# A change to a kernel

A Trainium2 kernel in raw Bass. Each change is traced through the code before it is run; then its result is given, and at the end why.

## The inputs

From the reference program:

~~~python
D_MODEL = 1024
BATCH = 1
SEQ = 256
DEPTH = 2
CTX_LEN = 256
GRID_W = 64
N_MOD = 9
D_FF = 2816
NORM_EPS = 1e-6
RWKV_HEAD = 64
D_RWKV = 3 * D_MODEL // 4
RWKV_HEADS = D_RWKV // RWKV_HEAD
DECAY_RANK = 64
ICLR_RANK = 64
GATE_RANK = 128
DECAY_SCALE = 0.606531
GN_EPS = 64e-5
D_FOURIER = D_MODEL // 4
FOURIER_GROUPS = 4
FOURIER_GROUP = D_FOURIER // FOURIER_GROUPS
D_A_IN = 3 * D_RWKV + DECAY_RANK + ICLR_RANK + GATE_RANK
D_EVEN_IN = D_A_IN + D_FOURIER
D_MIX_EVEN = D_RWKV + D_FOURIER
D_CONV = 3 * D_MODEL // 4
CONV_WIDTH = 31
POOL_WIDTHS = (2, 4, 8, 16)
D_POOL = D_MODEL // 4
POOL_GROUP = D_POOL // len(POOL_WIDTHS)
D_ODD_IN = 2 * D_CONV + D_POOL
D_MIX_ODD = D_CONV + D_POOL
HEAD_DIM = 64
ATTN_GROUPS = ((128, 1), (512, 4), (2048, 16))
N_GROUPS = len(ATTN_GROUPS)
HEADS_PER_GROUP = 6
N_ATTN_HEADS = N_GROUPS * HEADS_PER_GROUP
ATTN_WIDTH = N_ATTN_HEADS * HEAD_DIM
ATTN_OUT_WIDTH = HEADS_PER_GROUP * HEAD_DIM
NUM_BUCKETS = 32
MAX_DISTANCE = 2048
def setup_inputs(seed=0):
    out = dict(first_inputs(seed))
    for name, value in second_inputs(seed + 1).items():
        if name != "x":
            out[name + "_2"] = value
    return out
def setup_inputs(seed=0):
    import zlib
    import numpy as np
    out = dict(_drawn_inputs(seed))
    spreads = {}
    factors = {'ctx': 3.959,
     'c_ctx': 5.756,
     'e_k_k': 7.526,
     'e_gn_w': 7.342,
     'e_gn_b': 28.0,
     'o_conv_b': 8.0,
     'o_cnorm_g': 6.131,
     'o_pool_scale': 4.365,
     'rel_bias_2': 8.0,
     'b_in_2': 8.0}
    for name, (base, spread) in spreads.items():
        noise = np.random.default_rng([zlib.crc32(name.encode()), seed]).standard_normal(out[name].shape)
        drawn = base * np.exp(spread * noise) if base else spread * noise
        out[name] = __import__('jax').numpy.asarray(drawn.astype(out[name].dtype))
    for name, factor in factors.items():
        out[name] = (out[name] * factor).astype(out[name].dtype)
    return out
~~~

## The kernel

This version passes the check below. Parts that the changes do not touch are left out, as marked.

~~~python
from contextlib import ExitStack, contextmanager
import numpy as np
import concourse.bass as bass
from concourse import mybir
F32 = mybir.dt.float32
ALU = mybir.AluOpType
ACT = mybir.ActivationFunctionType
AX_X = mybir.AxisListType.X
P = 128
D = 1024
KD = D // P
SEQ = 256
# ... lines 13 to 17 left out
DS = 0.606531
GN_EPS = 64e-5
CONVW = 31
POOLW = (2, 4, 8, 16)
LAT = SEQ // P
BOTH_TILES = range(6, 19)
HEADS = 6
# ... lines 25 to 28 left out
RING = 4
SLOT = 2048
DOWN_SLOT = 11 * P
STREAM = []
ADA_TILES = 72
# ... lines 34 to 36 left out
ADA_ORDER = tuple(range(KD, 2 * KD)) + tuple(range(KD)) + tuple(range(2 * KD, 2 * ADA_TILES))
# ... lines 38 to 44 left out
STREAM += [("e_in", 11, 1, "cols", "e_w_in", 0, 0), ("e_out", 4, 1, "cols", "e_w_out", 0, 0)]
STREAM += _seven("f2_0", "ffn2_w_gu", DFF, "ffn2_w_down", 0) + _seven("f1_1", "ffn1_w_gu", DFF, "ffn1_w_down", 1)
STREAM += [("o_in", 6, 1, "pair", "o_w_in", 0, RW), ("o_q", 1, 1, "cols", "o_w_in", 0, 2 * RW),
# ... lines 48 to 62 stand in the diff
def place_stages():
    table, slot, group = {}, 0, 0
    for name, slots, per_group, cut, matrix, layer, col in STREAM:
        st = Stage()
        st.slots, st.per_group, st.cut, st.matrix, st.layer, st.col = slots, per_group, cut, matrix, layer, col
        st.first, st.group = slot, group
        table[name] = st
        slot, group = slot + slots, group + slots // per_group
    return table
ST = place_stages()
VEC = {}
# ... lines 74 to 78 left out
    VEC[_name] = (_at, _n)
    _at += _n
NVEC = _at
# ... lines 82 to 85 left out
    def step(self, name):
        engine = name.split(".")[0]
        assert name not in self.found, name
        self.count[engine] = self.count.get(engine, 0) + 1
        self.found[name] = [self.count[engine], 0]
        if engine in self.open:
            self.open[engine].append(name)
        return self.sems[engine], 1
    def past(self, name, i=0):
        if self.known is None:
            return self.sems[name.split(".")[0]], 1
        at, per = self.known[name]
        return self.sems[name.split(".")[0]], (at + per * i if per else at)
# ... lines 99 to 113 left out
        self.pos = (st.first + j) % RING
        self.turn = (st.first + j) // RING + i
        g = j // st.per_group
        self.group = st.group + g + (RING // st.per_group) * i
        self.par = (st.group + g) % 2
# ... lines 119 to 122 left out
def program(nc, A, known):
    S = Steps(known)
    step, past = S.step, S.past
    with ExitStack() as ctx:
        def sb(name, *shape):
            return ctx.enter_context(nc.sbuf_tensor(name, [P, *shape], F32))
        def sem(name):
            return ctx.enter_context(nc.semaphore(name))
        ring = sb("ring", RING, SLOT)
        h = sb("h", 2, KD, SEQ)
        y = sb("y", 2, KD, SEQ)
        vec = sb("vec", NVEC)
        mod = sb("mod", 2, NMOD, KD, 2)
        gain = sb("gain", 2, 3, KD, 2)
        gate = sb("gate", 2, 3, KD, 2)
        ones = sb("ones", P)
# ... lines 139 to 144 stand in the diff
        ps = ctx.enter_context(nc.psum_tensor("ps", [P, 8, 512], F32))
        cursor = [0]
        def take(*shape):
            n = int(np.prod(shape))
            ap = arena[:, cursor[0]:cursor[0] + n]
            cursor[0] += n
            assert cursor[0] <= arena_floats, (cursor[0], shape)
            letters = "abcde"[:len(shape)]
            if len(shape) > 1:
                ap = ap.rearrange(f"p ({' '.join(letters)}) -> p {' '.join(letters)}",
                                  **dict(zip(letters[1:], shape[1:])))
            return ap
        def V(name, k=0, n=1):
            at = VEC[name][0]
            if isinstance(k, int):
                return vec[:, at + k:at + k + n]
            return vec[:, bass.ds(k + at, n)]
        for e in ("pe", "dve", "act", "pool"):
            S.sems[e] = sem(f"{e}_step")
        cond_in = sem("cond_in")
        ada_landed = [sem(f"ada{k}_landed") for k in range(ADA_RING)]
# ... lines 166 to 171 stand in the diff
        ups_in = sem("ups_in")
        pool_in = sem("pool_params_in")
        two_in = sem("block_two_params_in")
        bias_out = sem("bias_out")
        strips_in = sem("strips_in")
        brow_in = sem("brow_in")
        out_done = sem("out_done")
        def slots(eng, engine, name, peel=False):
            st = ST[name]
            full, rest = divmod(st.slots, RING)
# ... lines 182 to 198 left out
        def slots_flat(name):
            st = ST[name]
            for j in range(st.slots):
                s = Slot(st, 0, 0)
                s.i, s.l, s.n, s.key = 0, j, st.first + j, f"{name}_u{j}"
                s.pos, s.turn = (st.first + j) % RING, (st.first + j) // RING
                g = j // st.per_group
                s.group, s.par, s.item = st.group + g, (st.group + g) % 2, g
                s.opens, s.half = j % st.per_group == 0, j % st.per_group
                s.closes = s.half == st.per_group - 1
                yield s
# ... lines 210 to 213 left out
        def quarter(s, i, n=4):
            return ring[:, s.pos, 512 * i:512 * i + n * P]
        def summed_at(s, name):
            return 34 * SEVEN.index(name.rsplit("_", 1)[0]) + (22 if name.endswith("_down") else 0) + s.l + 1
        BEFORE = {"n1": "f1_0_down", "n2": "e_out", "n3": "f2_0_down", "n4": "f1_1_down", "n5": "o_out", "n6": "f2_1_down"}
        def updated(name, g):
# ... lines 220 to 225 stand in the diff
            return ST[name].group + 2
        z_a = take(20, 2 * SEQ)
# ... lines 228 to 244 left out
        cursor[0] = big_at
# ... lines 246 to 272 left out
        cursor[0] = 0
# ... lines 274 to 284 left out
        CONV_DVE = KR - CONV_PE
        cursor[0] = arena_floats - CONV_PE * CONVW * P
# ... lines 287 to 289 left out
        cursor[0] = KF * SEQ
# ... lines 291 to 295 left out
        cursor[0] = KF * 512
# ... lines 297 to 299 left out
        cursor[0] = 0
        qk_a = take(18, SEQ)
        v_a = take(2, 1280)
        qk_r = take(16, SEQ)
        v_r = take(2, 2048)
        g_r = take(16, SEQ)
        gates = take(16, SEQ)
        brow = take(1280 + 2048)
# ... lines 308 to 310 left out
        pt_sb = take(6, P)
        a_m, a_nm, a_l, a_rl = take(2), take(2), take(2), take(2)
        rot_a, rot_b = take(2, SEQ), take(2, SEQ)
        cursor[0] = scratch_at
        st_sb = take(2, SEQ)
# ... lines 316 to 321 stand in the diff
        def tile_of(s, m, n=SEQ):
            return ps[:, s.par, m * SEQ:(m + 1) * SEQ] if n == SEQ else ps[:, 2 * s.par + m, 0:n]
        def tiles_of(s):
            return ps[:, s.par, :].rearrange("p (m t) -> p m t", m=2)
        def seg2(bank, n=1):
            return ps[:, bank, :].rearrange("p (s t) -> p s t", s=2)
        dist_bias = pt_sb.rearrange("p a b -> p (a b)")[:, 0:512]
        strips = bass.AP(A["scratch"].tensor, 255, [[511, P], [P * 512, 18], [1, SEQ]])
        UNITS = 2 * KR
        LEVELS = 6
# ... lines 332 to 340 left out
        QT = [(hd, qt) for hd in range(HEADS) for qt in range(2)]
# ... lines 342 to 349 left out
        def landed_by(name, s):
            return 16 * (s.turn + 1)
# ... lines 352 to 459 left out
        def _(pe):
            mm = nc.tensor.matmul
            def linear(name, x, n, kts=KD, tiles=2, ready=None, behind=None):
                st = ST[name]
                for s in (slots_flat(name) if ready or behind else slots(pe, "pe", name)):
                    pe.wait_ge(landed[s.pos], landed_by(name, s))
                    if s.opens:
                        pe.wait_ge(psum_free, s.group + 1)
                    for m in range(tiles):
                        for k in range(kts):
                            if ready and s.l == 0 and m == 0:
                                pe.wait_ge(*past(ready(k)))
                            w = ring[:, s.pos, (k * tiles + m) * P:(k * tiles + m + 1) * P]
                            if n == SEQ:
                                out, rhs_ = tile_of(s, m), x(k + kts * s.half)
                            else:
                                out, rhs_ = seg2(2 * s.par + m), x(k + kts * s.half)
                            last = mm(out, w, rhs_, start=(k == 0 and s.opens), stop=(k == kts - 1 and s.closes))
                    last.then_inc(slots_used, 1)
                    if behind and s.closes:
                        behind(s.item)
            def linear_tok(name, x):
                for s in slots(pe, "pe", name):
                    pe.wait_ge(landed[s.pos], landed_by(name, s))
                    pe.wait_ge(psum_free, s.group + 1)
                    for tt in range(2):
                        for k in range(KD):
                            last = mm(tile_of(s, tt), x(k)[:, tt * P:(tt + 1) * P],
                                      ring[:, s.pos, k * 256:(k + 1) * 256], start=(k == 0), stop=(k == KD - 1))
                    last.then_inc(slots_used, 1)
# ... lines 490 to 896 left out
            seven("f2_1", y1, "n5", sums_behind("n6"))
            pe.wait_ge(two_in, 80)
            mm(ps[0:18, 5, :], sc_sb[0:32, 0, 512:530], sc_sb[0:32, 0, 0:512], start=True, stop=True) \
# ... lines 900 to 930 stand in the diff
                def weights_t(n):
                    qt = QT[n][1]
# ... lines 933 to 942 stand in the diff
                    hd, qt = QT[n]
                    pe.wait_ge(*past(f"act.pt{l}_{n}"))
                    if n == 0:
                        pe.wait_ge(psum_free, released(f"qk_r{l}"))
                    if n >= 2:
                        pe.wait_ge(*past(f"act.ya{l}_{n - 2}"))
                    nb = 3 * (qt + 1)
# ... lines 950 to 965 stand in the diff
                def ret_out(hd):
                    pe.wait_ge(*past(f"dve.st{l}_{hd}"))
                    if hd == 0:
                        pe.wait_ge(psum_free, released(f"g_r{l}"))
# ... lines 970 to 992 stand in the diff
                    if n_v is not None:
                        values(n_v)
                    if n_t is not None:
                        weights_t(n_t)
# ... lines 997 to 1003 stand in the diff
                    if h_o is not None:
# ... lines 1005 to 1019 left out
        def _(act):
# ... lines 1021 to 1026 left out
            def norm(name, segs, l, idx, final=False):
                act.wait_ge(*past(f"pe.{name}_sum"))
                f(rs[:, 0:segs], seg2(4)[:, 0:segs], ACT.Sqrt, bias=V("eps6"), scale=1.0 / D) \
                    .then_inc(*step(f"act.{name}_std"))
                for k in range(KD):
                    if name == "n0":
                        act.wait_ge(*past(f"dve.ada_sum{ada_sum_of(ADA_FIRST + k)}"))
                    act.wait_ge(*past(f"dve.{name}_y{k}"))
                    if final:
                        last = f(h[:, 0, k], y[:, 0, k], ACT.Copy)
                    else:
                        for sgm in range(segs):
                            last = f(y[:, sgm, k], y[:, sgm, k], ACT.Identity,
                                     bias=mod[:, l, 3 * idx, k, sgm:sgm + 1])
                    last.then_inc(*step(f"act.{name}_y{k}"))
# ... lines 1042 to 1232 left out
            for l in range(2):
                def soften(n):
                    qt = QT[n][1]
                    act.wait_ge(*past(f"dve.nm{l}_{n}"))
                    width = P * (qt + 1)
                    view = sc_sb[:, n % 2].rearrange("p (g t) -> p g t", g=3)[:, :, 0:width]
                    f(view, view, ACT.Exp, bias=a_nm[:, n % 2:n % 2 + 1], accum_out=a_l[:, n % 2:n % 2 + 1]) \
                        .then_inc(*step(f"act.e{l}_{n}"))
# ... lines 1241 to 1258 stand in the diff
                        values_copy(n_v)
                    if n_t is not None:
# ... lines 1261 to 1266 stand in the diff
                        if at < 8:
                            f(g_r[:, 2 * at:2 * at + 2], g_r[:, 2 * at:2 * at + 2], ACT.Silu).then_inc(*step(f"act.g_r{l}_{at}"))
                        else:
                            pair = gates[:, 2 * at - 16:2 * at - 14]
                            f(pair, pair, ACT.Sigmoid).then_inc(*step(f"act.gate{l}_{at - 8}"))
                    if h_o is not None:
# ... lines 1273 to 1286 stand in the diff
                        f(h[:, 0, 2 * g:2 * g + 2], y[:, 0, 2 * g:2 * g + 2], ACT.Square).then_inc(*step(f"act.{name}_sq{g}"))
                    act.wait_ge(*past(f"pe.{name}_var"))
                    f(rs[:, 0], ps[:, 5, 0:SEQ], ACT.Sqrt, bias=V("eps5"), scale=1.0 / D).then_inc(*step(f"act.{name}_std"))
                    for k in range(KD):
                        act.wait_ge(*past(f"dve.{name}_y{k}"))
# ... lines 1292 to 1297 left out
        def _(v):
            tt, ts, stt = nc.vector.tensor_tensor, nc.vector.tensor_scalar, nc.vector.scalar_tensor_tensor
            links = [0]
            def link(ins):
                links[0] += 1
# ... lines 1303 to 1309 stand in the diff
                for k in range(KD):
# ... lines 1311 to 1316 stand in the diff
                tt(w_sums[:, s.pos, 2, 0:n * P], quarter(s, 0, n), quarter(s, 2, n), ALU.subtract).then_inc(dve_summed, 1)
            def first_own_sums(name):
                for s, stage in seven_slots(name)[0:2]:
                    own_sum(s, stage)
            def input_sums(name, src):
                first, second = src[:, 0:4], src[:, 4:8]
# ... lines 1323 to 1414 left out
            def gated(l, which):
                def finish(item, tiles):
                    for m in (0, 1):
                        k = 2 * item + m
                        last = stt(h[:, 0, k], tiles[:, m], gate[:, l, which, k, 0:1], h[:, 0, k], ALU.mult, ALU.add)
                    last.then_inc(psum_free, 1)
                return finish
# ... lines 1422 to 1427 stand in the diff
            nc.vector.memset(rs[:], 0.0).then_inc(psum_free, 2)
# ... lines 1429 to 1432 left out
            def adaln(count):
                for n in range(ada_at[0], min(ada_at[0] + count, 2 * ADA_TILES)):
                    l, col = divmod(ADA_ORDER[n], ADA_TILES)
# ... lines 1436 to 1767 left out
            for m in range(2):
                last = ts(y[:, 0, 6 + m], ps[:, 7, m * SEQ:(m + 1) * SEQ], V("pool_scale", m), None, ALU.mult)
            last.then_inc(*step("dve.pool_y"))
# ... lines 1771 to 1802 stand in the diff
                        v.wait_ge(*past(f"pe.pt{l}_{n - 2}"))
                    stt(view, src, 0.125, bias, ALU.mult, ALU.add).then_inc(*step(f"dve.s{l}_{n}"))
# ... lines 1805 to 1817 left out
                def rotate(n):
# ... lines 1819 to 1821 left out
                    else:
                        v.wait_ge(psum_free, released(f"v_r{l}"))
# ... lines 1824 to 1827 left out
                    tt(pair[:, 0], rot_a[:, 0], rot_b[:, 1], ALU.subtract)
# ... lines 1829 to 1835 stand in the diff
                    if n_s is not None:
                        score(n_s)
# ... lines 1838 to 1865 stand in the diff
                        nc.vector.reciprocal(o_rs, o_rs).then_inc(*step(f"dve.ors{l}_{h_n}"))
                        v.wait_ge(*past(f"dve.ors{l}_{h_n}"))
                        tt(o_sb, o_sb, o_rs.unsqueeze(1).to_broadcast([P, 4, SEQ]), ALU.mult).then_inc(*step(f"dve.on{l}_{h_n}"))
                    if h_y is not None:
                        v.wait_ge(*past(f"dve.on{l}_{h_y}"))
                        v.wait_ge(*past(f"act.g_r{l}_{2 * h_y + 1}"))
# ... lines 1872 to 1883 stand in the diff
                    tt(y[:, 0, 2 * s.l:2 * s.l + 2], tiles_of(s),
                       gates[:, 2 * s.l:2 * s.l + 2], ALU.mult).then_inc(psum_free, 1)
                v.wait_ge(psum_free, released(f"rp{l}"))
                for s in slots(v, "dve", f"rp{l}"):
                    v.wait_ge(slots_used, s.n + 1)
# ... lines 1889 to 1904 left out
                def layer_norm(name, which):
                    v.wait_ge(*past(f"pe.{name}_mean"))
# ... lines 1907 to 1912 stand in the diff
                    for k in range(KD):
                        stt(h[:, 0, k], y[:, 0, k], V("ln", (4 * l + 2 * which) * KD + k), rs[:, 0], ALU.mult, ALU.mult) \
                            .then_inc(*step(f"dve.{name}_y{k}"))
                add_scaled(f"out{l}", 2, f"fx_{l}")
                v.wait_ge(psum_free, released(f"fx_{l}_gu"))
# ... lines 1918 to 1940 left out
    pair = np.stack([np.stack([s < t, s <= t]), np.stack([s > t, s >= t])]).astype(float)
    reset = np.broadcast_to((np.arange(P) > 0).astype(float), (P, 4, P))
    own = np.concatenate([levels[:, :, 0:64, 0:64], levels[:, :, 64:, 64:]], 2)
# ... lines 1944 to 1974 left out
def _layout(x):
    f = np.float32
    tiles = lambda a: np.ascontiguousarray(np.asarray(a, f).reshape(-1, P).T)
    twice = lambda a: np.repeat(tiles(a), 2, 1)
    b_feat, b_rows = [], []
    for l in range(2):
        b = np.asarray(x["b_in_2"][l], f)
        at = np.cumsum([0, 1152, 1152, 1152, 1024, 1024, 2048, 2048, 1024, 1024])
# ... lines 1983 to 1986 left out
    cols = np.asarray(x["ada_w"], f).transpose(0, 2, 1).reshape(2 * ADA_TILES, P, D)[list(ADA_ORDER)]
    arrays["ada_t"] = cols.reshape(ADA_PAIRS, 2, P, D).transpose(0, 2, 1, 3)
    arrays["cond"] = np.concatenate([np.asarray(x["c"][0], f), np.asarray(x["c_ctx"], f)])[None]
# ... lines 1990 to 1998 stand in the diff
            other = w[:, :, col:] if isinstance(col, int) else np.asarray(x[col][layer], f).reshape(KD, P, -1)
            two = np.stack([a[:, :, 0:P * n_slots].reshape(KD, P, n_slots, P) for a in (w, other)])
            laid = two.transpose(3, 2, 1, 0, 4)
        elif cut == "down":
            laid = w.reshape(2, 11, P, KD, P).transpose(3, 0, 2, 1, 4)
        elif cut == "quarters":
            other = w[:, :, col:] if isinstance(col, int) else np.asarray(x[col][layer], f).reshape(KD, P, -1)
            two = np.stack([a[:, :, 0:P * n_slots].reshape(2, 4, P, n_slots, P) for a in (w, other)])
            laid = two[:, :, :, :, [i // 2 + 11 * (i % 2) for i in range(n_slots)]].transpose(4, 3, 0, 1, 2, 5)
# ... lines 2008 to 2016 left out
    vec = np.zeros((P, NVEC), f)
    def put(name, a):
        at, n = VEC[name]
# ... lines 2020 to 2024 left out
    put("final_g", tiles(x["final_g"]))
# ... lines 2026 to 2035 left out
    both = np.stack([np.asarray(x["x"][0], f), np.asarray(x["ctx"][0], f)])
# ... lines 2037 to 2039 left out
        cols = slice(t * P, (t + 1) * P)
# ... lines 2041 to 2057 left out
    inputs = {k: np.asarray(v) for k, v in inputs.items()}
# ... lines 2059 to 2061 left out
    for _ in range(2):
# ... lines 2063 to 2067 left out
~~~

## The check

Each version is built for the chip and then run in the instruction-level simulator with its race detector on. The run must end, and the outputs must be finite and agree with the reference within bounds. A version can fail by a data race, a semaphore race, a deadlock, NaN or inf, wrong values, a read of memory that it has not written, or a refusal by the build. The simulator fills memory that was never written with NaN and refuses most reads of bytes that still belong to an earlier tile.

## Change 1, to the kernel above

~~~diff
--- before.py
+++ after.py
@@ -48,15 +48,15 @@
            ("o_out", 4, 1, "cols", "o_w_out", 0, 0)]
 STREAM += _seven("f2_1", "ffn2_w_gu", DFF, "ffn2_w_down", 1)
 for _l in range(2):
-    STREAM += [(f"qk_a{_l}", 9, 1, "cols", "w_in_2", _l, 0), (f"v_a{_l}", 5, 1, "cols", "w_in_2", _l, 2304),
-               (f"qk_r{_l}", 8, 1, "cols", "w_in_2", _l, 3456), (f"v_r{_l}", 8, 1, "cols", "w_in_2", _l, 5504),
-               (f"g_r{_l}", 8, 1, "cols", "w_in_2", _l, 7552), (f"gate{_l}", 8, 1, "cols", "w_in_2", _l, 9600),
+    STREAM += [(f"qk_a{_l}", 9, 1, "quarters_cols", "w_in_2", _l, 0), (f"v_a{_l}", 5, 1, "quarters_cols", "w_in_2", _l, 2304),
+               (f"qk_r{_l}", 8, 1, "quarters_cols", "w_in_2", _l, 3456), (f"v_r{_l}", 8, 1, "cols", "w_in_2", _l, 5504),
+               (f"g_r{_l}", 8, 1, "quarters_cols", "w_in_2", _l, 7552), (f"gate{_l}", 8, 1, "quarters_cols", "w_in_2", _l, 9600),
                (f"ap{_l}", 4, 1, "flat", "w_attn_proj_2", _l, 0), (f"rp{_l}", 8, 1, "tall", "w_ret_proj_2", _l, 0),
                (f"out{_l}", 4, 1, "cols", "w_out_2", _l, 0)]
     STREAM += _seven(f"fx_{_l}", "w_ffn_gate_2", "w_ffn_up_2", "w_ffn_down_2", _l)
 WEIGHTS = ("ffn1_w_gu", "ffn1_w_down", "ffn2_w_gu", "ffn2_w_down", "e_w_in", "e_w_out", "o_w_in", "o_w_out",
            "w_in_2", "w_attn_proj_2", "w_ret_proj_2", "w_out_2", "w_ffn_gate_2", "w_ffn_up_2", "w_ffn_down_2")
-SLOT_USED = {"cols": SLOT, "pair": SLOT, "down": DOWN_SLOT, "tall": SLOT, "flat": 3 * 256, "quarters": SLOT,
+SLOT_USED = {"cols": SLOT, "pair": SLOT, "down": DOWN_SLOT, "tall": SLOT, "flat": 3 * 256, "quarters": SLOT, "quarters_cols": SLOT,
              "quarters_down": SLOT}
 class Stage:
     pass
@@ -139,6 +139,7 @@
         blk = sb("blk", P)
         ident = sb("ident", P)
         rs = sb("rs", 2, SEQ)
+        bias_step = sb("bias_step", 66)
         sg = sb("sg", 2, 2 * SEQ)
         arena_floats = 36500
         arena = sb("arena", arena_floats)
@@ -166,6 +167,7 @@
         landed = [sem(f"slot{k}_landed") for k in range(RING)]
         slots_used = sem("slots_used")
         psum_free = sem("psum_free")
+        projection_summed = sem("projection_weights_summed")
         pool_summed, dve_summed = sem("pool_weights_summed"), sem("dve_weights_summed")
         vec_in, x_in, mats_in = sem("vec_in"), sem("x_in"), sem("mats_in")
         even_in = sem("even_params_in")
@@ -220,6 +222,21 @@
             return ST[name].group + g + 3
         def squares_of(name):
             return (y[:, 0:2], 1) if name == "n1" else (squares.unsqueeze(1), 2)
+        PROJECTIONS = {"qk_a": (0, 0), "v_a": (9, None), "qk_r": (14, 18), "g_r": (22, 34), "gate": (30, 50)}
+        def stage_of(name):
+            return name[:-1], int(name[-1])
+        def projected_at(s, name):
+            base, l = stage_of(name)
+            return 38 * l + PROJECTIONS[base][0] + s.l + 1
+        def bias_at(s, name):
+            base, l = stage_of(name)
+            return 66 * l + PROJECTIONS[base][1] + 2 * s.l
+        def projection_sums(s, name):
+            return (late_sums if name[0] == "g" else early_sums)[:, s.n % 2]
+        def projection_quads(s, name):
+            return (late_quads if name[0] == "g" else early_quads)[:, s.n % 2]
+        def quarters_bank(s):
+            return ps[:, 2 * s.par:2 * s.par + 2, :].rearrange("p a b -> p (a b)").rearrange("p (a t) -> p a t", t=P)
         def seven_slots(name):
             return [(s, name + part) for part in ("_gu", "_down") for s in slots_flat(name + part)]
         def released(name):
@@ -316,6 +333,11 @@
         o_sb = take(4, SEQ)
         o_sq = take(4, SEQ)
         o_rs = take(SEQ)
+        cursor[0] = 15360
+        early_sums, early_quads, row_steps = take(2, 4, 512), take(2, 4, P), take(5, P)
+        cursor[0] = 0
+        late_sums, late_quads = take(2, 4, 512), take(2, 4, P)
+        h_sums = y[:, 0].rearrange("p k t -> p (k t)").rearrange("p (i j t) -> p i j t", i=4, j=4)
         y_a = h[:, 1, 0:6, :].rearrange("p a b -> p (a b)")[:, 0:3 * SEQ].rearrange("p (a b) -> p a b", a=3)
         rope = h[:, 1, 6:8, :]
         decay = y[:, 1].rearrange("p (h m) t -> p h m t", m=2)
@@ -900,31 +922,54 @@
                 .then_inc(*step("pe.dist"))
             for l in range(2):
                 normed = "n6" if l == 0 else "ln01"
-                linear(f"qk_a{l}", h1, SEQ, ready=lambda k: f"act.{normed}_y{k}")
-                linear_tok(f"v_a{l}", h1)
-                def half_slot(s, name, m, by_token):
+                def projected(s, name, numbers):
+                    base, _ = stage_of(name)
+                    sums = projection_sums(s, name)
+                    early, late = slice(0, P), slice(P, SEQ)
+                    weights = {1: quarter(s, 0), 2: quarter(s, 1), 4: quarter(s, 3), 5: sums[:, 0], 6: sums[:, 1],
+                               7: sums[:, 2], 3: sums[:, 3]}
+                    inputs = {1: lambda j: h1(j)[:, early], 2: lambda j: h1(4 + j)[:, early], 3: lambda j: h1(4 + j)[:, late],
+                              5: lambda j: h_sums[:, 0, j], 6: lambda j: h_sums[:, 1, j], 7: lambda j: h_sums[:, 2, j],
+                              4: lambda j: h_sums[:, 3, j]}
+                    for number in numbers:
+                        if number == 1:
+                            pe.wait_ge(landed[s.pos], landed_by(name, s))
+                            pe.wait_ge(psum_free, s.group + 1)
+                        if number == 5:
+                            pe.wait_ge(projection_summed, projected_at(s, name))
+                        if base == "qk_a" and s.l == 0 and number > 3:
+                            pe.wait_ge(*past(f"dve.h{l}_in{number}"))
+                        for j in range(4):
+                            if base == "qk_a" and s.l == 0 and number < 3:
+                                pe.wait_ge(*past(f"act.{normed}_y{j + 4 * (number - 1)}"))
+                            w, x = weights[number][:, j * P:(j + 1) * P], inputs[number](j)
+                            last = mm(quarters_bank(s)[:, REGION[number]], *((x, w) if base == "v_a" else (w, x)),
+                                      start=(j == 0 and number in (1, 5)), stop=(j == 3), skip_group_check=True)
+                    if numbers[-1] == 4:
+                        last.then_inc(slots_used, 1)
+                def half_tokens(s, name, m):
                     if m == 0:
                         pe.wait_ge(landed[s.pos], landed_by(name, s))
                         pe.wait_ge(psum_free, s.group + 1)
                     for k in range(KD):
-                        if by_token:
-                            w, x = h1(k)[:, m * P:(m + 1) * P], ring[:, s.pos, k * 256:(k + 1) * 256]
-                        else:
-                            w, x = ring[:, s.pos, (2 * k + m) * P:(2 * k + m + 1) * P], h1(k)
-                        last = mm(tile_of(s, m), w, x, start=(k == 0), stop=(k == KD - 1))
+                        last = mm(ps[:, 2 * s.par, m * SEQ:(m + 1) * SEQ], h1(k)[:, m * P:(m + 1) * P],
+                                  ring[:, s.pos, k * 256:(k + 1) * 256], start=(k == 0), stop=(k == KD - 1))
                     if m == 1:
                         last.then_inc(slots_used, 1)
+                HALF = ((1, 2, 5, 7), (6, 3, 4))
                 def scores(n):
                     hd, qt = QT[n]
                     rows = slice((hd % 2) * 64, (hd % 2) * 64 + 64)
                     nk = P * (qt + 1)
                     if n:
                         pe.wait_ge(*past(f"dve.s{l}_{n - 1}"))
-                    else:
-                        pe.wait_ge(psum_free, released(f"v_a{l}"))
+                    elif l == 0:
+                        pe.wait_ge(*past("dve.dist_bias"))
+                    if n >= 2:
+                        pe.wait_ge(*past(f"act.pt{l}_{n - 2}"))
                     for g in range(3):
                         tile = (g * HEADS + hd) // 2
-                        last = mm(ps[:, 2 + g // 2, (g % 2) * SEQ:(g % 2) * SEQ + nk],
+                        last = mm(ps[:, 4 + g // 2, (g % 2) * SEQ:(g % 2) * SEQ + nk],
                                   qk_a[rows, tile, qt * P:(qt + 1) * P], qk_a[rows, 9 + tile, 0:nk],
                                   start=True, stop=True)
                     last.then_inc(*step(f"pe.s{l}_{n}"))
@@ -933,10 +978,12 @@
                     pe.wait_ge(*past(f"dve.p{l}_{n}"))
                     if n:
                         pe.wait_ge(*past(f"act.pt{l}_{n - 1}"))
+                    if n + 1 < len(QT):
+                        pe.wait_ge(*past(f"dve.s{l}_{n + 1}"))
                     nb = 3 * (qt + 1)
                     for b in range(nb):
                         g, kt = b // (qt + 1), b % (qt + 1)
-                        last = nc.tensor.transpose(ps[:, 4 + b // 4, (b % 4) * P:(b % 4 + 1) * P],
+                        last = nc.tensor.transpose(ps[:, 5 + (b + 2) // 4, (b + 2) % 4 * P:((b + 2) % 4 + 1) * P],
                                                    sc_sb[:, n % 2, g * SEQ + kt * P:g * SEQ + (kt + 1) * P], ident[:])
                     last.then_inc(*step(f"pe.pt{l}_{n}"))
                 def values(n):
@@ -950,16 +997,19 @@
                     for b in range(nb):
                         g, kt = b // (qt + 1), b % (qt + 1)
                         col = (g * HEADS + hd) * 64
-                        last = mm(ps[(hd % 2) * 64:(hd % 2) * 64 + 64, 6 + n % 2, 0:P], v_a[:, kt, col:col + 64],
+                        last = mm(ps[(hd % 2) * 64:(hd % 2) * 64 + 64, 7, n % 2 * P:(n % 2 + 1) * P], v_a[:, kt, col:col + 64],
                                   pt_sb[:, b], start=(b == 0), stop=(b == nb - 1))
                     last.then_inc(*step(f"pe.ya{l}_{n}"))
                 def ret_scores(hd):
                     pe.wait_ge(*past(f"dve.rot{l}_{4 + hd}"))
                     if hd:
                         pe.wait_ge(*past(f"dve.st{l}_{hd - 1}"))
+                    else:
+                        pe.wait_ge(*past(f"act.pt{l}_{len(QT) - 1}"))
+                        pe.wait_ge(*past(f"act.ya{l}_{len(QT) - 1}"))
                     for mt in range(2):
                         for k in range(2):
-                            last = mm(ps[:, 2, mt * SEQ:(mt + 1) * SEQ],
+                            last = mm(ps[:, 4, mt * SEQ:(mt + 1) * SEQ],
                                       qk_r[:, 8 + 2 * hd + k, mt * P:(mt + 1) * P], qk_r[:, 2 * hd + k],
                                       start=(k == 0), stop=(k == 1))
                     last.then_inc(*step(f"pe.st{l}_{hd}"))
@@ -970,23 +1020,31 @@
                     for vt in range(4):
                         for mt in range(2):
                             col = hd * 512 + vt * P
-                            last = mm(ps[:, 3 + vt // 2, (vt % 2) * SEQ:(vt % 2 + 1) * SEQ],
+                            last = mm(ps[:, 5 + vt // 2, (vt % 2) * SEQ:(vt % 2 + 1) * SEQ],
                                       v_r[:, mt, col:col + P], st_sb[:, mt], start=(mt == 0), stop=(mt == 1))
                     last.then_inc(*step(f"pe.o{l}_{hd}"))
                 def ret_mean(hd):
                     pe.wait_ge(*past(f"act.o{l}_{hd}"))
+                    if hd:
+                        pe.wait_ge(*past(f"act.ostd{l}_{hd - 1}"))
                     for vt in range(4):
-                        last = mm(ps[:, 5, 0:SEQ], ones[:], o_sb[:, vt], start=(vt == 0), stop=(vt == 3))
+                        last = mm(ps[:, 7, 0:SEQ], ones[:], o_sb[:, vt], start=(vt == 0), stop=(vt == 3))
                     last.then_inc(*step(f"pe.omean{l}_{hd}"))
                 def ret_var(hd):
                     pe.wait_ge(*past(f"act.osq{l}_{hd}"))
                     for vt in range(4):
-                        last = mm(ps[:, 6, 0:SEQ], ones[:], o_sq[:, vt], start=(vt == 0), stop=(vt == 3))
+                        last = mm(ps[:, 7, SEQ:2 * SEQ], ones[:], o_sq[:, vt], start=(vt == 0), stop=(vt == 3))
                     last.then_inc(*step(f"pe.ovar{l}_{hd}"))
+                for name in (f"qk_a{l}", f"v_a{l}"):
+                    for s in slots_flat(name):
+                        projected(s, name, HALF[0] + HALF[1])
                 with_attention = [(s, f"{n}{l}") for n in ("qk_r", "v_r") for s in slots_flat(f"{n}{l}")]
                 for i in range(HALVES):
                     s, name = with_attention[i // 2]
-                    half_slot(s, name, i % 2, name[0] == "v")
+                    if i < 16:
+                        projected(s, name, HALF[i % 2])
+                    else:
+                        half_tokens(s, name, i % 2)
                     n_s, n_t, n_v = attention_at(i)
                     if n_s is not None:
                         scores(n_s)
@@ -997,7 +1055,7 @@
                 with_retention = [(s, f"{n}{l}") for n in ("g_r", "gate") for s in slots_flat(f"{n}{l}")]
                 for i in range(HALVES):
                     s, name = with_retention[i // 2]
-                    half_slot(s, name, i % 2, False)
+                    projected(s, name, HALF[i % 2])
                     h_s, h_o, h_m, h_v, _, _ = retention_at(i)
                     if h_s is not None:
                         ret_scores(h_s)
@@ -1241,18 +1299,26 @@
                 def weights_copy(n):
                     act.wait_ge(*past(f"pe.pt{l}_{n}"))
                     nb = 3 * (QT[n][1] + 1)
-                    last = f(pt_sb.rearrange("p a b -> p (a b)")[:, 0:min(nb, 4) * P], ps[:, 4, 0:min(nb, 4) * P], ACT.Copy)
-                    if nb > 4:
-                        last = f(pt_sb.rearrange("p a b -> p (a b)")[:, 4 * P:nb * P], ps[:, 5, 0:(nb - 4) * P], ACT.Copy)
-                    last.then_inc(*step(f"act.pt{l}_{n}"))
+                    f(pt_sb.rearrange("p a b -> p (a b)")[:, 0:nb * P],
+                      ps[:, 5:7, :].rearrange("p a b -> p (a b)")[:, SEQ:SEQ + nb * P], ACT.Copy).then_inc(*step(f"act.pt{l}_{n}"))
                 def values_copy(n):
                     hd, qt = QT[n]
                     act.wait_ge(*past(f"pe.ya{l}_{n}"))
                     rows = slice((hd % 2) * 64, (hd % 2) * 64 + 64)
-                    f(y_a[rows, hd // 2, qt * P:(qt + 1) * P], ps[rows, 6 + n % 2, 0:P], ACT.Copy) \
+                    f(y_a[rows, hd // 2, qt * P:(qt + 1) * P], ps[rows, 7, n % 2 * P:(n % 2 + 1) * P], ACT.Copy) \
                         .then_inc(*step(f"act.ya{l}_{n}"))
+                def first_product(s, name):
+                    act.wait_ge(slots_used, s.n + 1)
+                    f(projection_quads(s, name)[:, 3], quarters_bank(s)[:, 0], ACT.Identity, bias=V("b_in", bias_at(s, name))) \
+                        .then_inc(*step(f"act.{s.key}_one"))
+                for s in slots_flat(f"qk_a{l}"):
+                    first_product(s, f"qk_a{l}")
+                qk_r_slots = list(slots_flat(f"qk_r{l}"))
+                gate_slots = [(s, f"{n}{l}") for n in ("g_r", "gate") for s in slots_flat(f"{n}{l}")]
                 for i in range(HALVES):
                     n_s, n_t, n_v = attention_at(i)
+                    if i % 2 and i < 16:
+                        first_product(qk_r_slots[i // 2], f"qk_r{l}")
                     if n_s is not None:
                         soften(n_s)
                     if n_v is not None:
@@ -1261,6 +1327,8 @@
                         weights_copy(n_t)
                 for i in range(HALVES + 1):
                     _, h_o, h_m, h_v, _, _ = retention_at(i)
+                    if i % 2:
+                        first_product(*gate_slots[i // 2])
                     if i and i % 2 == 0:
                         at = i // 2 - 1
                         act.wait_ge(psum_free, ST[f"g_r{l}"].group + at + 3)
@@ -1273,14 +1341,14 @@
                         act.wait_ge(*past(f"pe.o{l}_{h_o}"))
                         if h_o:
                             act.wait_ge(*past(f"dve.yb{l}_{h_o - 1}"))
-                        f(o_sb.rearrange("p a b -> p (a b)"), ps[:, 3:5, :].rearrange("p a b -> p (a b)"), ACT.Copy) \
+                        f(o_sb.rearrange("p a b -> p (a b)"), ps[:, 5:7, :].rearrange("p a b -> p (a b)"), ACT.Copy) \
                             .then_inc(*step(f"act.o{l}_{h_o}"))
                     if h_m is not None:
                         act.wait_ge(*past(f"dve.ocen{l}_{h_m}"))
                         f(o_sq, o_sb, ACT.Square).then_inc(*step(f"act.osq{l}_{h_m}"))
                     if h_v is not None:
                         act.wait_ge(*past(f"pe.ovar{l}_{h_v}"))
-                        f(o_rs, ps[:, 6, 0:SEQ], ACT.Sqrt, bias=V("eps5"), scale=1.0 / 512).then_inc(*step(f"act.ostd{l}_{h_v}"))
+                        f(o_rs, ps[:, 7, SEQ:2 * SEQ], ACT.Sqrt, bias=V("eps5"), scale=1.0 / 512).then_inc(*step(f"act.ostd{l}_{h_v}"))
                 def layer_norm(name, which):
                     for g in range(4):
                         act.wait_ge(*past(f"dve.{name}_cen{g}"))
@@ -1303,7 +1371,9 @@
                 name = f"dve.link{links[0]}"
                 ins.then_inc(*step(name))
                 return name
-            def norm(name, segs, gains):
+            def norm(name, segs, gains, meanwhile=None):
+                if meanwhile:
+                    whole_sum(*meanwhile)
                 v.wait_ge(*past(f"act.{name}_std"))
                 nc.vector.reciprocal(rs[:, 0:segs], rs[:, 0:segs]).then_inc(*step(f"dve.{name}_rstd"))
                 v.wait_ge(*past(f"dve.{name}_rstd"))
@@ -1311,6 +1381,23 @@
                     for sgm in range(segs):
                         last = stt(y[:, sgm, k], h[:, sgm, k], gains(k, sgm), rs[:, sgm], ALU.mult, ALU.mult)
                     last.then_inc(*step(f"dve.{name}_y{k}"))
+            def projection_sum(s, name, part):
+                both, less, own, rest = (projection_sums(s, name)[:, i] for i in range(4))
+                if part == 0:
+                    v.wait_ge(landed[s.pos], landed_by(name, s))
+                    tt(both, quarter(s, 2), quarter(s, 3), ALU.add).then_inc(*step(f"dve.both_{s.key}"))
+                    tt(own, quarter(s, 0), quarter(s, 2), ALU.subtract)
+                elif part == 1:
+                    v.wait_ge(*past(f"dve.both_{s.key}"))
+                    tt(less, both, quarter(s, 0), ALU.subtract).then_inc(*step(f"dve.less_{s.key}"))
+                else:
+                    v.wait_ge(*past(f"dve.less_{s.key}"))
+                    tt(rest, quarter(s, 1), less, ALU.subtract).then_inc(projection_summed, 1)
+            def projection_slots(l):
+                return [(s, f"{n}{l}") for n in PROJECTIONS for s in slots_flat(f"{n}{l}")]
+            def whole_sum(s, name):
+                for part in range(3):
+                    projection_sum(s, name, part)
             def own_sum(s, stage):
                 n = pairs_of(s, stage)[0]
                 v.wait_ge(landed[s.pos], landed_by(stage, s))
@@ -1422,6 +1509,8 @@
             def scaled_sum(item, tiles):
                 hv = h[:, 0, 2 * item:2 * item + 2, :]
                 stt(hv, hv, ALPHA, tiles, ALU.mult, ALU.add).then_inc(psum_free, 1)
+            tt(bias_step[:], vec[:, VEC["b_in"][0] + 1:VEC["b_in"][0] + 132:2], vec[:, VEC["b_in"][0]:VEC["b_in"][0] + 132:2],
+               ALU.subtract).then_inc(*step("dve.bias_step"))
             gate_f = gate[:].rearrange("p a b c d -> p (a b c d)")
             mod_f = mod[:].rearrange("p a b c d -> p (a b c d)")
             v.wait_ge(vec_in, 16)
@@ -1771,32 +1860,72 @@
             add_gated("o_out", 1, 1, 1, 2, "f2_1")
             norm("n5", 1, gains(1, 2))
             seven("f2_1", y[:, 0], "n5", gated(1, 2))
-            norm("n6", 1, lambda k, sgm: V("final_g", k))
+            norm("n6", 1, lambda k, sgm: V("final_g", k), meanwhile=projection_slots(0)[0])
             v.wait_ge(*past("pe.dist"))
             tt(dist_bias[0:18], ps[0:18, 5, :], sc_sb[0:18, 1, 0:512], ALU.add).then_inc(*step("dve.dist_bias"))
-            def biased(name, dst, at):
-                for s in slots(v, "dve", name):
+            DESTINATION = {"qk_a": qk_a, "qk_r": qk_r, "g_r": g_r, "gate": gates}
+            def projection_out(s, name, ahead):
+                base, l = stage_of(name)
+                bank, quad = quarters_bank(s), projection_quads(s, name)
+                if base == "v_a":
+                    at = 256 * s.l
+                    lo, hi, second = v_a[:, 0, at:at + P], v_a[:, 1, at:at + P], v_a[:, :, at + P:at + 2 * P]
                     v.wait_ge(slots_used, s.n + 1)
-                    for m in range(2):
-                        last = ts(dst[:, bass.ds(2 * s.l + m, 1), :], tiles_of(s)[:, m:m + 1],
-                                  V("b_in", at + m + 2 * s.l), None, ALU.add)
-                    last.then_inc(psum_free, 1)
-            def biased_tok(name, dst, at):
-                for s in slots(v, "dve", name):
-                    v.wait_ge(slots_used, s.n + 1)
-                    row = brow[:, bass.ds(at + 256 * s.l, 256)]
-                    tt(dst[:, :, bass.ds(256 * s.l, 256)], tiles_of(s),
-                       row.unsqueeze(1).to_broadcast([P, 2, 256]), ALU.add).then_inc(psum_free, 1)
+                    tt(quad[:, 3], bank[:, 0], brow[:, at:at + P], ALU.add).then_inc(*step(f"dve.{s.key}_one"))
+                    v.wait_ge(*past(f"dve.{s.key}_one"))
+                else:
+                    tiles = DESTINATION[base]
+                    lo, hi = tiles[:, 2 * s.l, 0:P], tiles[:, 2 * s.l, P:SEQ]
+                    second = tiles[:, 2 * s.l + 1].rearrange("p (a t) -> p a t", a=2)
+                    v.wait_ge(*past(f"act.{s.key}_one"))
+                tt(quad[:, 0], quad[:, 3], bank[:, 2], ALU.add).then_inc(*step(f"dve.{s.key}_two"))
+                tt(lo, quad[:, 3], bank[:, 1], ALU.add)
+                if ahead:
+                    projection_sum(*ahead, 0)
+                v.wait_ge(*past(f"dve.{s.key}_two"))
+                tt(quad[:, 2], quad[:, 0], bank[:, 5], ALU.add).then_inc(*step(f"dve.{s.key}_three"))
+                if base == "v_a":
+                    tt(quad[:, 1], quad[:, 0], bank[:, 3], ALU.add).then_inc(*step(f"dve.{s.key}_plain"))
+                    v.wait_ge(*past(f"dve.{s.key}_plain"))
+                    tt(quad[:, 1], quad[:, 1], row_steps[:, s.l], ALU.add).then_inc(*step(f"dve.{s.key}_four"))
+                else:
+                    at = bias_at(s, name) // 2
+                    stt(quad[:, 1], quad[:, 0], bias_step[:, at:at + 1], bank[:, 3], ALU.add, ALU.add) \
+                        .then_inc(*step(f"dve.{s.key}_four"))
+                if ahead:
+                    projection_sum(*ahead, 1)
+                v.wait_ge(*past(f"dve.{s.key}_three"))
+                tt(hi, quad[:, 2], bank[:, 6], ALU.add)
+                v.wait_ge(*past(f"dve.{s.key}_four"))
+                tt(second, quad[:, 1:2].to_broadcast([P, 2, P]), bank[:, 4:6], ALU.add).then_inc(psum_free, 1)
+                if ahead:
+                    projection_sum(*ahead, 2)
+            def h_input_sums(l, normed):
+                first, second = h[:, 0, 0:4], h[:, 0, 4:8]
+                v.wait_ge(*past(f"act.{normed}_y3"))
+                tt(h_sums[:, 0], first[:, :, P:], first[:, :, 0:P], ALU.subtract).then_inc(*step(f"dve.h{l}_in5"))
+                v.wait_ge(*past(f"act.{normed}_y{KD - 1}"))
+                tt(h_sums[:, 2], second[:, :, P:], first[:, :, P:], ALU.subtract).then_inc(*step(f"dve.h{l}_in7"))
+                v.wait_ge(*past(f"dve.h{l}_in5"))
+                tt(h_sums[:, 1], second[:, :, P:], h_sums[:, 0], ALU.subtract).then_inc(*step(f"dve.h{l}_in6"))
+                v.wait_ge(*past(f"dve.h{l}_in6"))
+                tt(h_sums[:, 3], second[:, :, 0:P], h_sums[:, 1], ALU.subtract).then_inc(*step(f"dve.h{l}_in4"))
             for l in range(2):
-                v.wait_ge(*past(f"act.n6_y{KD - 1}" if l == 0 else f"act.ln01_y{KD - 1}"))
-                biased(f"qk_a{l}", qk_a, 66 * l)
-                v.wait_ge(brow_in, 16 * (l + 1))
-                biased_tok(f"v_a{l}", v_a, 0)
+                todo = projection_slots(l)
+                h_input_sums(l, "n6" if l == 0 else "ln01")
+                whole_sum(*todo[1])
+                for n in range(14):
+                    if n == 9:
+                        v.wait_ge(brow_in, 16 * (l + 1))
+                        rows = brow[:, 0:1280].rearrange("p (n m t) -> p n m t", n=5, m=2)
+                        tt(row_steps, rows[:, :, 1], rows[:, :, 0], ALU.subtract).then_inc(*step(f"dve.row_steps{l}"))
+                        v.wait_ge(*past(f"dve.row_steps{l}"))
+                    projection_out(*todo[n], todo[n + 2])
                 def score(n):
                     hd, qt = QT[n]
                     width = P * (qt + 1)
                     view = sc_sb[:, n % 2].rearrange("p (g t) -> p g t", g=3)[:, :, 0:width]
-                    src = ps[:, 2:4, :].rearrange("p a (g t) -> p (a g) t", t=SEQ)[:, 0:3, 0:width]
+                    src = ps[:, 4:6, :].rearrange("p a (g t) -> p (a g) t", t=SEQ)[:, 0:3, 0:width]
                     bias = strip.rearrange("p (g x) t -> p g x t", g=3)[:, :, hd, SEQ - width:]
                     v.wait_ge(*past(f"pe.s{l}_{n}"))
                     if n >= 2:
@@ -1829,7 +1958,7 @@
                     tt(pair[:, 1], rot_b[:, 0], rot_a[:, 1], ALU.add).then_inc(*step(f"dve.rot{l}_{n}"))
                 v.wait_ge(two_in, 80)
                 v.wait_ge(strips_in, 16)
-                qk_r_slots, v_r_slots = list(slots_flat(f"qk_r{l}")), list(slots_flat(f"v_r{l}"))
+                v_r_slots = list(slots_flat(f"v_r{l}"))
                 for i in range(HALVES):
                     n_s = attention_at(i)[0]
                     n_p = attention_at(i - 2)[0]
@@ -1838,28 +1967,29 @@
                     if n_p is not None:
                         weights_of(n_p)
                     if i % 2 and i < 16:
-                        s = qk_r_slots[i // 2]
-                        v.wait_ge(slots_used, s.n + 1)
-                        for m in range(2):
-                            last = ts(qk_r[:, 2 * s.l + m], tile_of(s, m), V("b_in", 66 * l + 18 + m + 2 * s.l), None, ALU.add)
-                        last.then_inc(psum_free, 1)
+                        n = 14 + i // 2
+                        projection_out(*todo[n], todo[n + 2] if n + 2 < 22 else None)
                     elif i % 2:
                         s = v_r_slots[i // 2 - 8]
                         v.wait_ge(slots_used, s.n + 1)
                         row = brow[:, 1280 + 256 * s.l:1536 + 256 * s.l]
-                        tt(v_r[:, :, 256 * s.l:256 * s.l + 256], tiles_of(s), row.unsqueeze(1).to_broadcast([P, 2, 256]),
+                        both = ps[:, 2 * s.par, :].rearrange("p (m t) -> p m t", m=2)
+                        tt(v_r[:, :, 256 * s.l:256 * s.l + 256], both, row.unsqueeze(1).to_broadcast([P, 2, 256]),
                            ALU.add).then_inc(psum_free, 1)
                         rotate(i // 2 - 8)
-                gate_slots = list(slots_flat(f"g_r{l}")) + list(slots_flat(f"gate{l}"))
+                        if i == 29:
+                            v.wait_ge(*past(f"pe.ya{l}_{len(QT) - 1}"))
+                        if i >= 29:
+                            whole_sum(*todo[22 + (i - 29) // 2])
                 for i in range(HALVES):
                     h_s, _, h_m, _, h_n, h_y = retention_at(i)
                     if h_s is not None:
                         v.wait_ge(*past(f"pe.st{l}_{h_s}"))
-                        tt(st_sb.rearrange("p a b -> p (a b)"), ps[:, 2, :], decay[:, h_s].rearrange("p a b -> p (a b)"),
+                        tt(st_sb.rearrange("p a b -> p (a b)"), ps[:, 4, :], decay[:, h_s].rearrange("p a b -> p (a b)"),
                            ALU.mult).then_inc(*step(f"dve.st{l}_{h_s}"))
                     if h_m is not None:
                         v.wait_ge(*past(f"pe.omean{l}_{h_m}"))
-                        stt(o_sb, ps[:, 5, 0:SEQ].unsqueeze(1).to_broadcast([P, 4, SEQ]), -1.0 / 512, o_sb,
+                        stt(o_sb, ps[:, 7, 0:SEQ].unsqueeze(1).to_broadcast([P, 4, SEQ]), -1.0 / 512, o_sb,
                             ALU.mult, ALU.add).then_inc(*step(f"dve.ocen{l}_{h_m}"))
                     if h_n is not None:
                         v.wait_ge(*past(f"act.ostd{l}_{h_n}"))
@@ -1872,12 +2002,8 @@
                         gh = g_r[:, 4 * h_y:4 * h_y + 4]
                         tt(gh, gh, o_sb, ALU.mult).then_inc(*step(f"dve.yb{l}_{h_y}"))
                     if i % 2:
-                        s = gate_slots[i // 2]
-                        dst, at = (g_r, 34) if i < 16 else (gates, 50)
-                        v.wait_ge(slots_used, s.n + 1)
-                        for m in range(2):
-                            last = ts(dst[:, 2 * s.l + m], tile_of(s, m), V("b_in", 66 * l + at + m + 2 * s.l), None, ALU.add)
-                        last.then_inc(psum_free, 1)
+                        n = 22 + i // 2
+                        projection_out(*todo[n], todo[n + 2] if n + 2 < 38 else None)
                 v.wait_ge(*past(f"act.gate{l}_7"))
                 for s in slots(v, "dve", f"ap{l}"):
                     v.wait_ge(slots_used, s.n + 1)
@@ -1907,6 +2033,8 @@
                     for g in range(4):
                         stt(y[:, 0, 2 * g:2 * g + 2], ps[:, 4, 0:SEQ].unsqueeze(1).to_broadcast([P, 2, SEQ]), -1.0 / D,
                             h[:, 0, 2 * g:2 * g + 2], ALU.mult, ALU.add).then_inc(*step(f"dve.{name}_cen{g}"))
+                    if (l, which) == (0, 1):
+                        whole_sum(*projection_slots(1)[0])
                     v.wait_ge(*past(f"act.{name}_std"))
                     nc.vector.reciprocal(rs[:, 0], rs[:, 0]).then_inc(*step(f"dve.{name}_rstd"))
                     v.wait_ge(*past(f"dve.{name}_rstd"))
@@ -1990,9 +2118,11 @@
     for name, n_slots, per_group, cut, matrix, layer, col in STREAM:
         w = np.asarray(x[matrix][layer], f)
         w = w.reshape(-1, P, w.shape[1])
-        if cut == "cols" and name[:3] == "v_a":
-            w = np.concatenate([w[:, :, col:col + 1152], np.zeros((KD, P, P), f)], 2)
-            laid = w.reshape(KD, P, n_slots, 256).transpose(2, 1, 0, 3)
+        if cut == "quarters_cols":
+            two = w[:, :, col:col + 256 * n_slots]
+            if name[:3] == "v_a":
+                two = np.concatenate([w[:, :, col:col + 1152], np.zeros((KD, P, P), f)], 2)
+            laid = two.reshape(2, 4, P, n_slots, 2, P).transpose(3, 2, 4, 0, 1, 5)
         elif cut == "cols":
             laid = w[:, :, col:col + 256 * n_slots].reshape(KD, P, n_slots, 256).transpose(2, 1, 0, 3)
         elif cut == "pair":
~~~

### Trace

1. The diff, hunk by hunk.
 - Stages qk_a, v_a, qk_r, g_r and gate take the cut `quarters_cols`; v_r stays `cols`. `SLOT_USED` gains the name.
 - New SBUF tensor `bias_step` [P, 66] and new semaphore `projection_summed`.
 - Helpers for counts, bias columns, sum buffers and the bank pair `quarters_bank`.
 - Arena views: `early_sums`, `early_quads` and `row_steps` from 15360, `late_sums` and `late_quads` from 0, `h_sums` over `y[:, 0]`.
 - PE: `projected` and `half_tokens` replace `linear`/`linear_tok`/`half_slot`; attention moves to banks 4 to 7, retention likewise.
 - ACT: `first_product`, one-instruction `weights_copy`, moved bank reads.
 - DVE: `norm(..., meanwhile)`, `projection_sum`, the `bias_step` instruction, `projection_out`, `h_input_sums`, moved banks, prefetched sums, one sum in `layer_norm`.
 - Host: the `quarters_cols` layout.

2. Host layout. `two.reshape(2, 4, P, n_slots, 2, P).transpose(3, 2, 4, 0, 1, 5)` gives slot, partition, column half, K half, j, column. So `quarter(s, 0)` and `quarter(s, 1)` are the first column half for K tiles 0-3 and 4-7, and quarters 2 and 3 the second. For v_a, 1152 + 128 = 1280 = 5 × 256. The shapes close.

3. Counts. `projected_at` has bases 0, 9, 14, 22, 30 with 9 + 5 + 8 + 8 + 8 = 38, matching 38 * l. DVE runs the sums in `projection_slots` order: slot 0 in `norm`, slot 1 by `whole_sum(*todo[1])`, then n + 2 up to 15 from the first loop, 16 to 21 in the qk_r loop, 22 and 23 at i = 29 and 31, then 24 to 37. Each adds one, so PE waits on the right value.

4. Arithmetic. With A0, A1 = quarters 0, 1 and B0, B1 = quarters 2, 3, the sums are both = B0 + B1, less = B0 + B1 − A0, own = A0 − B0, rest = A1 − less. That is the seven-product (Winograd) form. Output `lo` is product 1 plus product 2 plus bias, read from regions 0 and 1. `REGION` is left out, so the rest of the region numbering cannot be checked.

5. Arena overlaps. qk_a 4608, v_a 2560, qk_r 4096, v_r 4096 end at 15360, where `early_sums` begins; the early set is 4096 + 1024 + 640 = 5760 floats and lies over g_r and the first part of gates. Those are written only after the qk_r slots are used, so the early set is dead by then. The late set covers 0 to 5120, over qk_a and part of v_a. Its first write, at i = 29, is behind `v.wait_ge(*past(f"pe.ya{l}_{len(QT) - 1}"))`, after the last reader of both. The earlier owners of 15360 during the FFN stages are in left-out lines.

6. Double buffers. Does `first_product` for slot n overwrite `quads[:, 3]` while DVE still reads it for slot n − 2? ACT waits for `slots_used` of n, PE opened that slot after `pe.wait_ge(psum_free, s.group + 1)`, and `psum_free` for n − 2 is raised by the last `tt(second, ...)`, which follows all the quad reads. Closed.

7. PSUM banks. Projections use banks 0-3. Scores use 4 and the low half of 5, transposes the high half of 5 and 6, values bank 7. Bank 5 is shared: `weights_t(n)` waits for `dve.s{l}_{n + 1}`, so DVE is not reading bank 5 when PE transposes there, and `scores(n)` waits for `act.pt{l}_{n - 2}`. Bank 7 is written for n while ACT may copy n − 1; `values(n)` waits for `act.pt{l}_{n}`, and ACT issues `values_copy` before `weights_copy` within an iteration. Whether that covers n − 1 depends on `attention_at`, which is left out; no finding is drawn.

8. `h_sums` over y. `h_sums[:, 0]` covers y tiles 0 and 1 and follows `act.{normed}_y3`; the others follow y7, or chains from it. For n6, ACT has copied those y tiles to h by then. Products 4 to 7 of the first slot wait for `dve.h{l}_in{number}`; later slots follow on PE in order. Closed.

9. `bias_step`. Its reader is the `stt` with `bias_step[:, at:at + 1]`; at for qk_a is 33 l + slot, at most 33 + 32 = 65, inside 66. The slices `b_in + 1 : b_in + 132 : 2` and `b_in : b_in + 132 : 2` each hold 66 columns. Both operands are SBUF fp32 on VectorE, legal. The write is ordered before the reader through the later `dve` step waits.

10. Who has written `vec` when this instruction runs? The printed order on the vector queue is:
 `tt(bias_step[:], vec[:, ...], vec[:, ...], ALU.subtract).then_inc(*step("dve.bias_step"))`
 then `gate_f = ...`, `mod_f = ...`, then `v.wait_ge(vec_in, 16)`.
 The two assignments are Python views and emit nothing. The wait stands after the read. Everything printed above it on this engine is a definition or a Python assignment; the definitions are `link`, `norm`, `projection_sum`, `projection_slots`, `whole_sum`, `own_sum`, `first_own_sums`, `input_sums`, `gated`, `scaled_sum`. Lines 1323 to 1414 are left out in part; they sit between definitions of the same kind, and the next printed instruction after the wait is the opening memset of `rs` with `psum_free` 2, which starts the bank credits. No earlier printed wait on `vec_in` precedes it.

11. Consequence, first trip. At the start VectorE has nothing to wait for, so it reads 132 columns of `vec` at once. The load of `vec` is a DMA whose completion is `vec_in` reaching 16; the Trainium skill's DMA page puts a fixed cost of about 2 µs on a transfer, says the data has landed only once the full increment has come, and engines do not synchronise on their own. So a DMA write and a VectorE read of the same SBUF bytes have no ordering edge between them. The read would also take unwritten bytes, NaN in the simulator, which then reach every second tile of qk_a through `bias_step`.

12. Remaining places. `row_steps` reads brow only after `v.wait_ge(brow_in, 16 * (l + 1))` and is itself waited on. v_a's bias uses the same rows. `V("b_in", ...)` in `first_product` runs on ACT long after the adaln stages. Nothing there adds a fault.

13. Weighing. The one fault the printed lines show is the read of `vec` ahead of its wait; it stands at the head of the vector queue and is unordered on every schedule. The same access could surface as a read of unwritten memory or as NaN, but the pair of accesses without an order is what the race detector is meant to report. The forecast is a data race on `vec` between its load and the `bias_step` subtraction, with NaN the next most likely face.

Verdict before the run: it fails with a data race (chance of passing: 5 in 100).

### Result

The version read memory that it had not written, or went out of bounds.

~~~text
RuntimeError: Attempt to read data for sbuf tensor vec (id: 9) accessed memory that's uninitialized
~~~

## Trying a fix

Step 10 found this fault: the `bias_step` subtraction stands before `v.wait_ge(vec_in, 16)`. The message names its source, sbuf tensor `vec` (id 9), as uninitialized: the load has not landed. The repair puts that read behind the existing wait; with the read there, a second wait would add nothing.

~~~diff
--- before.py
+++ after.py
@@ -1510,9 +1510,9 @@
                 hv = h[:, 0, 2 * item:2 * item + 2, :]
                 stt(hv, hv, ALPHA, tiles, ALU.mult, ALU.add).then_inc(psum_free, 1)
-            tt(bias_step[:], vec[:, VEC["b_in"][0] + 1:VEC["b_in"][0] + 132:2], vec[:, VEC["b_in"][0]:VEC["b_in"][0] + 132:2],
-               ALU.subtract).then_inc(*step("dve.bias_step"))
             gate_f = gate[:].rearrange("p a b c d -> p (a b c d)")
             mod_f = mod[:].rearrange("p a b c d -> p (a b c d)")
             v.wait_ge(vec_in, 16)
+            tt(bias_step[:], vec[:, VEC["b_in"][0] + 1:VEC["b_in"][0] + 132:2], vec[:, VEC["b_in"][0]:VEC["b_in"][0] + 132:2],
+               ALU.subtract).then_inc(*step("dve.bias_step"))
             nc.vector.memset(rs[:], 0.0).then_inc(psum_free, 2)
             nc.vector.memset(mod[:], 0.0).then_inc(*step("dve.mod_zero"))
~~~

The subtraction now runs only after the full count of the `vec` load. It keeps its place as a counted DVE step, the 66 columns fit, and later DVE step waits still order it before its reader. No space or count changes. The remaining risk is a fault hidden so far, in the arena overlaps, in `REGION` or in the bank 5 and 7 schedule, parts of which rest on left-out lines. A pass is likelier than not. Chance of passing: 80 in 100.

The patched version passed the check.

The run confirms that moving the one subtraction behind `v.wait_ge(vec_in, 16)` is enough; the patched version was not run on a chip. The patch cures the fault with a wait that was already there and adds no new one. It gives up no part of the change, only the start of the subtraction ahead of the load. The one hunk was tested alone, and the printed lines show no other place to mend.

## Why change 1 failed

The rule that decides is that memory never written may as a rule not be read; it comes from the check's description. That the full increment of 16 means landed comes from the Trainium skill's DMA page. Before the change the wait on `vec_in` stood ahead of the printed VectorE reads of the tensor.

A chip would be harmed: an earlier read may take whatever SBUF held, and wrong differences would enter the `stt` for the second column half of the `qk_a`, `qk_r`, `g_r` and `gate` slots.

The trace in hindsight. Steps 10 and 11 reached the cause. Step 13 went wrong in naming what is met first. It said the unordered pair "is what the race detector is meant to report" and ranked NaN second, which put the read of unwritten memory that it had also named below both, though the check's text lists that read as its own failure. Step 11 had already noted that VectorE reads "at once". At that moment the bytes are unwritten, so the read itself is refused before any pair is reported or any NaN travels on. Step 11's picture of NaN reaching qk_a did not come about in this run, which stopped with the error on `vec`.

Step 9 placed the writer of `bias_step` before its reader but did not ask there who had written its source; step 10 did. The counts of steps 3, 5 and 9 hold on recount: 38 sums per layer, 5760 floats in the early set, 65 as the last column of `bias_step`. The last `gate` slot of layer 1 reaches that column; step 9 gave the bound under `qk_a`, whose last slot reaches only 41. The patched version passed, so no second fault lay behind this one in the check.

To carry over. When a change adds an instruction that derives a table from a loaded parameter tensor, check that the instruction is ordered after the load's completion, by a wait for the full count ahead of it on its own engine's queue or by a wait on a step that itself follows the completion. If it stands at the head of the queue and reads bytes that are still unwritten, expect the simulator to report an uninitialized read before a race.
